# A change to a kernel

A Trainium2 kernel in Tile for eight cores. Each change is traced through the code before it is run; then its result is given, and at the end why.

## The inputs

From the reference program:

~~~python
D_MODEL = 2048
BATCH = 1
SEQ = 256
DEPTH = 1
POOL_WINDOWS = (2, 4, 8, 16)
POOL_GROUPS = 4
POOL_GROUP_DIM = D_MODEL // 16
POOL_WIDTH = POOL_GROUPS * POOL_GROUP_DIM
SB_HEAD_DIM = 128
SB_HEADS = D_MODEL // 256
SB_WIDTH = SB_HEADS * SB_HEAD_DIM
SB_BLOCK = 128
GLA_HEADS = 4
GLA_DK = D_MODEL // 16
GLA_DV = D_MODEL // 16
GLA_KEY_WIDTH = GLA_HEADS * GLA_DK
GLA_WIDTH = GLA_HEADS * GLA_DV
GLA_RANK = 16
GLA_TAU = 16.0
GLA_CHUNK = 64
N_BRANCH = 3
D_FF = ((8 * D_MODEL // 3 + 255) // 256) * 256
RMS_EPS = 1e-6
IN_WIDTHS = (POOL_WIDTH, SB_WIDTH, SB_WIDTH, SB_WIDTH,
             GLA_KEY_WIDTH, GLA_KEY_WIDTH, GLA_WIDTH, GLA_WIDTH, GLA_RANK,
             N_BRANCH * D_MODEL)
IN_COLS = POOL_WIDTH + 3 * SB_WIDTH + 2 * GLA_KEY_WIDTH + 2 * GLA_WIDTH + GLA_RANK + N_BRANCH * D_MODEL
kernel_name = "hybrid_pool_stickbreak_gla_gated"
_first_inputs = setup_float32
_narrow_inputs = setup_float32
~~~

The reference program's inputs, by name, type and shape, before any split over the cores:

~~~text
x: bfloat16 [1, 256, 2048]
c: bfloat16 [1, 2048]
w_ada: bfloat16 [1, 2048, 12288]
b_ada: bfloat16 [1, 12288]
g_norm1: bfloat16 [1, 2048]
w_in: bfloat16 [1, 2048, 11792]
w_pool: bfloat16 [1, 4, 128, 128]
pool_scale: bfloat16 [1, 4, 128]
sb_q_gain: bfloat16 [1, 128]
sb_k_gain: bfloat16 [1, 128]
gla_w_a2: bfloat16 [1, 16, 512]
gla_b_a2: bfloat16 [1, 512]
gla_out_gain: bfloat16 [1, 128]
w_br_pool: bfloat16 [1, 512, 2048]
w_br_sb: bfloat16 [1, 1024, 2048]
w_br_gla: bfloat16 [1, 512, 2048]
w_out: bfloat16 [1, 2048, 2048]
g_norm2: bfloat16 [1, 2048]
w_ff_gate: bfloat16 [1, 2048, 5632]
w_ff_up: bfloat16 [1, 2048, 5632]
w_ff_down: bfloat16 [1, 5632, 2048]
~~~

## The kernel

This version passes the check below. Parts that the changes do not touch are left out, as marked.

~~~python
import numpy as np
import ml_dtypes
from concourse import mybir, bass
import concourse.replica_groups as rg
BF = mybir.dt.bfloat16
F32 = mybir.dt.float32
U8 = mybir.dt.uint8
AF = mybir.ActivationFunctionType
OP = mybir.AluOpType
P = 128
D = 2048
KT = 16
FF = 704
EPS = 1e-6
LEVELS = (64, 32, 16, 8, 4, 2, 1)
RSP = float(P ** -0.5)
def input_shard_spec():
    return {}
def _consts():
    j = np.arange(P)[:, None]
    i = np.arange(P)[None, :]
    lower = (j > i).astype(np.uint8)
# ... lines 23 to 46 left out
def kernel(tc, ins, outs):
# ... lines 48 to 61 left out
    def after(a, b):
        tc.add_manual_dep(a.ins, b.ins.name,
                          mybir.DependencyInfo(mybir.DependencyClass.Sync, mybir.DependencyReason.DATA), reason="order")
    def wload(dst, src, depth=3, gate=None):
        i_ = nc.sync.dma_start(out=dst, in_=src)
        if gate is not None:
            after(i_, gate)
        elif len(last) >= depth:
            after(i_, last[-depth])
        last.append(i_)
        return i_
    def kload(dst, src, parts=2, gate=None):
        v = src.rearrange("(k p) c -> p k c", p=P)
        n = dst.shape[1] // parts
        for h in range(parts):
            wload(dst[:, h * n:(h + 1) * n, :], v[:, h * n:(h + 1) * n, :], gate=gate if h == 0 else None)
    with tc.sbuf_pool(name="w", bufs=1) as wp, tc.sbuf_pool(name="s", bufs=1) as sp, \
            tc.psum_pool(name="ps", bufs=8) as pp:
        def ps(name, shape=None, dt=F32):
            return pp.tile(shape or [P, 512], dt, name=name, tag="p", bufs=8)
        def w8(name, n=256):
            return wp.tile([P, KT, n], BF, name=name, tag="w8", bufs=6)
        dmy = sp.tile([P, 1], F32, name="dmy")
        dmo = sp.tile([P, 1], F32, name="dmo")
        nc.vector.memset(dmy[:], 0.0)
        def preload(f):
            nc.scalar.activation(dmo[:], dmy[:], f)
        preload(AF.Tanh)
        stg = sp.tile([P, P], BF, name="stg")
        nc.vector.memset(stg[:], 0.0)
        cst8 = sp.tile([P, 4 * P], U8, name="cst8")
# ... lines 93 to 97 left out
        ones = sp.tile([P, P], BF, name="ones")
        nc.vector.memset(ones[:], 1.0)
        mhalf = sp.tile([P, 2], F32, name="mhalf")
# ... lines 101 to 111 left out
        wa_own = sp.tile([P, 2, 16], BF, name="wa_own")
# ... lines 113 to 116 left out
        for t in range(2):
            xt_ = sp.tile([P, D], BF, name=f"x{t}", tag=f"e{t}")
            wload(xt_[:], x[t * P:(t + 1) * P, :])
            xt.append(xt_)
        wada = {}
        def load_ada(j, parts=2):
            wada[j] = w8(f"wada{j}")
            kload(wada[j][:], w_ada[:, bass.ds(pid * 256 + j * D, 256)], parts)
# ... lines 125 to 132 left out
        mod = sp.tile([P, 12], F32, name="mod")
        m1f = sp.tile([P, 20], F32, name="m1")
        m1 = m1f[:].bitcast(BF)
        m1rf = sp.tile([P, 8, 20], F32, name="m1r")
        m1r = m1rf[:].bitcast(BF)
        g4 = sp.tile([P, 4, 256], BF, name="g4")
        sg = sp.tile([P, 256], BF, name="sg")
        qk = sp.tile([P, 2, 256], F32, name="qk")
        snd = sp.tile([P, 256], F32, name="snd", tag="k1", bufs=2)
        vn = sp.tile([P, 2, 256], BF, name="vn")
        snv = sp.tile([P, 256], BF, name="snv")
        ys = [sp.tile([P, 256], BF, name=f"ys{i}") for i in range(2)]
        yr = [sp.tile([P, 8, 256], BF, name=f"yr{i}") for i in range(2)]
        ms = [sp.tile([P, 2, P], BF, name=f"ms{t}") for t in range(2)]
        mr = [sp.tile([P, 8, 2, P], BF, name=f"mr{t}") for t in range(2)]
        XW = (129, 130)
        xsf = [sp.tile([P, XW[t]], F32, name=f"xs{t}") for t in range(2)]
        xs = [b[:].bitcast(BF) for b in xsf]
        xrf = [sp.tile([P, 8, XW[t]], F32, name=f"xr{t}") for t in range(2)]
        xr = [b[:].bitcast(BF) for b in xrf]
        os_ = [sp.tile([P, 256], BF, name=f"os{t}") for t in range(2)]
        or_ = [mr[t][:].rearrange("p r c f -> p r (c f)") for t in range(2)]
        fr = [yr[t][:].rearrange("p r f -> p (r f)").rearrange("p (c r f) -> p c r f", c=2, r=8) for t in range(2)]
        wblk = {}
        def load_blk(name, off, width=P):
            if width == 256:
                wblk[name] = w8(name)
                kload(wblk[name][:], w_in[:, bass.ds(off, width)])
            else:
                wblk[name] = wp.tile([P, KT, width], BF, name=f"w_{name}", tag="w4", bufs=6)
                kload(wblk[name][:], w_in[:, bass.ds(off, width)])
        wA = w8("wA", 272)
        wA_src = w_in[:, bass.ds(pid // 4 * 256 + (1 - hb * par) * (hb * 1024 + par * 512 + 3584), 256)].rearrange("(k p) c -> p k c", p=P)
        pmat = sp.tile([P, 384], BF, name="pmat")
        parc = sp.tile([P, 2], F32, name="parc")
        wa2 = sp.tile([16, P], BF, name="wa2")
        ba2 = sp.tile([1, P], BF, name="ba2")
        wpool = sp.tile([P, P], BF, name="wpool")
        nc.sync.dma_start(out=wa2[:], in_=ins["gla_w_a2"][0][:, bass.ds(pg * 128, 128)])
        nc.sync.dma_start(out=ba2[:], in_=ins["gla_b_a2"][:, bass.ds(pg * 128, 128)])
        nc.sync.dma_start(out=parc[:], in_=par_d[bass.ds(pid, 1)].rearrange("g s t -> (g s) t"))
        wload(wA[:, 0:8, 0:256], wA_src[:, 0:8])
        wload(wA[:, 8:10, 0:256], wA_src[:, 8:10])
# ... lines 176 to 180 left out
        wload(wblk["X"][:, 8:16], wX_src[:, 8:16])
        nc.sync.dma_start(out=wpool[:], in_=ins["w_pool"][0][bass.ds(pg, 1)].rearrange("g c d -> (g c) d"))
        nc.sync.dma_start(out=pmat[:], in_=pool_d[bass.ds(pg, 1)].rearrange("g s t -> (g s) t"))
        load_blk("C", pg * 128 + par * (pg * 128 - 2560) + 5120, 256)
        xo = sp.tile([P, 2, 256], BF, name="xo")
        for j in range(2):
            load_blk(f"G{j}", pid * 256 + (5648 + j * D), 256)
        ident = sp.tile([P, P], F32, name="ident")
        identb = sp.tile([P, P], BF, name="identb")
        nc.vector.tensor_copy(out=identb[:], in_=eye8)
        nc.vector.tensor_copy(out=ident[:], in_=eye8)
        col = sp.tile([P, 40], F32, name="col")
        th = sp.tile([P, KT], F32, name="th")
        hc = sp.tile([P, KT], F32, name="hc")
        cT = sp.tile([P, KT], BF, name="cT")
        qgs = sp.tile([P, 1], F32, name="qgs")
        BAD, G1, G2, QG, KG, PSC, OG = 16, 28, 30, 32, 33, 34, 35
        def small():
            pst = ps("pst", [P, P], BF)
            nc.tensor.transpose(pst[:], stg[:], identb[:])
            nc.vector.tensor_copy(out=col[:], in_=pst[:, 0:40])
            nc.scalar.activation(th[:], col[:, 0:16], AF.Tanh, scale=0.5)
            nc.vector.tensor_scalar(out=hc[:], in0=col[:, 0:16], scalar1=0.5, scalar2=None, op0=OP.mult)
            nc.vector.scalar_tensor_tensor(out=cT[:], in0=th[:], scalar=1.0, in1=hc[:], op0=OP.add, op1=OP.mult)
            nc.vector.tensor_scalar(out=qgs[:], in0=col[:, QG:QG + 1], scalar1=RSP, scalar2=None, op0=OP.mult)
        def rsqrt_mean(buf):
            nc.gpsimd.tensor_tensor(out=buf, in0=buf, in1=mhalf[:, 0:buf.shape[-1]], op=OP.pow)
        def ada(j, dst=None):
            pm = [ps(f"pm{c}") for c in range(2)]
            for k in range(KT):
                for c in range(2):
                    mm_ = nc.tensor.matmul(pm[c][:, 0:1], wada[j][:, k, c * P:(c + 1) * P], cT[:, k:k + 1],
                                     start=(k == 0), stop=(k == KT - 1))
            dst = mod[:, 2 * j:2 * j + 2] if dst is None else dst
            for c in range(2):
                i = BAD + 2 * j + c
                w_ = nc.vector.tensor_tensor(out=dst[:, c:c + 1], in0=pm[c][:, 0:1], in1=col[:, i:i + 1], op=OP.add)
            return mm_
        shared = [m1rf[:], g4[:, 1:4], qk[:, 1], vn[:, 1]] + [b[:] for b in yr + mr + xrf]
        with tc.collective(replica_groups=[list(range(8))], shared_outs=shared, sems=18) as cc:
            sems = list(cc.sems)
            def bcast(dst, src, repeat=None, rearrange=None):
                s = sems.pop()
                inc = cc.remote_dma_broadcast_einops(dst, src, remote_sem=s, repeat=repeat, rearrange=rearrange)
                cc.wait_inc(s, inc, acquire=[dst])
            blks = [nc.cur_bb.bb]
            def swap(dst, *sends):
                s = sems.pop()
                for arm in tc.SwitchCoreId([mybir.EngineType.Pool], n=128):
                    for xor, to, src in sends:
                        peer = rg.get_cc_xor_peer_info(arm.logical, xor)
                        cc.remote_dma(to, src, remote_sem=s, pid=peer.peer_pid, routing_id=peer.peer_routing_id, dma_engine_mask=peer.peer_dma_mask)
                blks.append(nc.cur_bb.bb)
                cc.wait_inc(s, 16 * len(sends), acquire=[dst])
            def warm(n):
                pw = ps("pw")
                for _ in range(n):
                    nc.tensor.matmul(pw[:, 0:256], identb[:], identb[:].unsqueeze(1).to_broadcast([P, 2, P]), start=True, stop=True)
            ss = sp.tile([P, 2, 2], F32, name="ss")
            xns = [sp.tile([P, D], BF, name=f"xn{t}", tag=f"e{2 + t}") for t in range(2)]
            rs1 = sp.tile([P, 2], F32, name="rs1")
            xnT = sp.tile([P, KT, 256], BF, name="xnT")
            for t in range(2):
# ... lines 244 to 246 left out
                r_ = rs1[:, t:t + 1]
                nc.gpsimd.tensor_tensor(out=r_, in0=ss[:, t, 0:1], in1=ss[:, t, 1:2], op=OP.add)
                nc.gpsimd.tensor_scalar(out=r_, in0=r_, scalar1=1.0 / D, scalar2=EPS, op0=OP.mult, op1=OP.add)
                rsqrt_mean(r_)
            for t in range(2):
                nc.vector.tensor_scalar(out=xns[t][:], in0=xt[t][:], scalar1=rs1[:, t:t + 1], scalar2=None, op0=OP.mult)
            warm(12)
            small()
            cst = sp.tile([P, 17 * P], BF, name="cst")
            bits = sp.tile([P, 17 * P], U8, name="bits")
            def unpack(a, b):
                for n in range(a, b):
                    nc.vector.tensor_scalar(out=bits[:, n * P:(n + 1) * P], in0=cst8[:, n // 8 * P:(n // 8 + 1) * P],
                                            scalar1=n % 8, scalar2=1, op0=OP.logical_shift_right, op1=OP.bitwise_and)
            for t in range(2):
                nc.gpsimd.tensor_copy(out=xo[:, t, :], in_=xt[t][:, bass.ds(gpid * 256, 256)])
            for t in range(2):
                for q in range(2):
# ... lines 265 to 269 left out
                    if q == 0:
                        nc.scalar.copy(out=dst, in_=pt[:])
                    else:
                        nc.vector.tensor_copy(out=dst, in_=pt[:])
            ada(1)
            warm(8)
            nc.vector.scalar_tensor_tensor(out=m1f[:, 0:2], in0=mod[:, 2:4], scalar=1.0, in1=col[:, G1:G1 + 2], op0=OP.add, op1=OP.mult)
            m1b = nc.vector.tensor_copy(out=m1[:, 8:40], in_=wa_own[:].rearrange("p c a -> p (c a)"))
            a0w = ada(0, m1f[:, 2:4])
            after(last[gA], a0w)
            bcast(m1rf[:], m1f[:], repeat="R p f -> S p R f")
            warm(10)
            nc.gpsimd.tensor_copy(out=wA[:, :, 256:272].rearrange("p (r c) a -> p r c a", c=2), in_=m1r[:, :, 8:40].rearrange("p r (c a) -> p r c a", c=2))
            hT = sp.tile([P, KT, 256], BF, name="hT")
            who = "DADDADDADDADDADP"
            for k in range(KT):
                r, c = divmod(k, 2)
                sc, sh = m1rf[:, r, c:c + 1], m1rf[:, r, 2 + c:3 + c]
                if who[k] == "A":
                    nc.scalar.activation(hT[:, k, :], xnT[:, k, :], AF.Identity, scale=sc, bias=sh)
                else:
                    e_ = nc.vector if who[k] == "D" else nc.gpsimd
                    e_.tensor_scalar(out=hT[:, k, :], in0=xnT[:, k, :], scalar1=sc, scalar2=sh, op0=OP.mult, op1=OP.add)
            unpack(0, 17)
            nc.gpsimd.tensor_copy(out=cst[:, 0:9 * P], in_=bits[:, 0:9 * P])
            preload(AF.Softplus)
            late = sp.tile([P, 2048], F32, name="late", tag="xnT")
            x1n = late[:, 768:1280].rearrange("p (t c) -> p t c", t=2)
            v2 = sp.tile([P, 2], F32, name="v2")
            gah = sp.tile([P, 2], F32, name="gah")
            AW = (P, P + 1)
            sx2 = [sp.tile([P, 2, P], BF, name=f"sx2{t}") for t in range(2)]
            fs = [sp.tile([P, 2, 8, P], BF, name=f"fs{t}", tag=f"e{1 + 2 * t}") for t in range(2)]
            def projT(name, c, p_):
                for k in range(KT):
                    nc.tensor.matmul(p_[:, 0:256], wblk[name][:, k, c * P:(c + 1) * P], hT[:, k, :], start=(k == 0), stop=(k == KT - 1))
                    yield
# ... lines 307 to 321 left out
            def fill(n):
                for _ in range(n):
                    if next(queue, 1) == 1:
                        return
            def bc(ap, n):
                return ap.unsqueeze(1).to_broadcast([P, n, P])
            pA = [ps(f"pA{t}") for t in range(2)]
            for k in range(KT):
                for t in range(2):
                    nc.tensor.matmul(pA[t][:, 0:272], hT[:, k, t * P:(t + 1) * P], wA[:, k, :], start=(k == 0), stop=(k == KT - 1))
            lo = sp.tile([P, 2, 16], BF, name="lo")
            for t in range(2):
                nc.vector.tensor_copy(out=lo[:, t, :], in_=pA[t][:, 256:272])
            for t in range(2):
                nc.scalar.copy(out=g4[:, 0, t * P:(t + 1) * P], in_=pA[t][:, bass.ds(shb * P, P)])
            for t in range(2):
                nc.vector.tensor_copy(out=sg[:, t * P:(t + 1) * P], in_=pA[t][:, bass.ds((1 - vhb) * P, P)])
# ... lines 339 to 341 left out
            lowT = sp.tile([16, 256], BF, name="lowT")
# ... lines 343 to 353 left out
            gn = sp.tile([P, 256], BF, name="gn")
# ... lines 355 to 357 left out
            for t in range(2):
                w_ = nc.vector.tensor_copy(out=snd[:, t * P:(t + 1) * P], in_=pX1[t][:, bass.ds((1 - vpar) * P, P)])
            for t in range(2):
                nc.scalar.copy(out=qk[:, 0, t * P:(t + 1) * P], in_=pX1[t][:, bass.ds(spar * P, P)])
            ssq = sp.tile([P, 4], F32, name="ssq")
            rqk = sp.tile([P, 4], F32, name="rqk")
            sqj = sp.tile([P, P], BF, name="sqj")
            def sumsq(b):
                for t in range(2):
                    nc.scalar.activation(sqj[:], qk[:, b, t * P:(t + 1) * P], AF.Square, accum_out=ssq[:, 2 * b + t:2 * b + t + 1])
                r_ = ssq[:, 2 * b:2 * b + 2]
                nc.gpsimd.tensor_scalar(out=r_, in0=r_, scalar1=1.0 / P, scalar2=EPS, op0=OP.mult, op1=OP.add)
                rsqrt_mean(r_)
            swap(qk[:, 1], (1, qk[:, 1], snd[:]))
            sumsq(0)
            sbm = sp.tile([P, 384], BF, name="sbm")
# ... lines 374 to 376 left out
            sbn = sp.tile([P, 384], F32, name="sbn")
            nc.gpsimd.tensor_scalar(out=sbn[:], in0=sbm[:], scalar1=-1.0, scalar2=30000.0, op0=OP.add, op1=OP.mult)
            E = sp.tile([P, 2, 8, P], BF, name="E", tag="e0")
            qe = sp.tile([P, 2, 8, P], BF, name="qe", tag="e1")
            ke = sp.tile([P, 2, 8, P], BF, name="ke", tag="e2")
            gt_ = sp.tile([P, D], BF, name="gt", tag="e3")
# ... lines 383 to 396 left out
            qkg = sp.tile([P, 512], BF, name="qkg")
# ... lines 398 to 403 left out
            for b in range(2):
                src_ = ssq[:, bass.ds(2 * gpar, 2)] if b == 0 else ssq[:, bass.ds(2 - 2 * gpar, 2)]
                nc.gpsimd.tensor_copy(out=rqk[:, 2 * b:2 * b + 2], in_=src_)
            fill(25)
            qks = sp.tile([P, 2, 2, P], F32, name="qks")
            for b in range(2):
                slot = bass.ds(vpar if b == 0 else 1 - vpar, 1)
                for t in range(2):
                    nc.vector.tensor_scalar(out=qks[:, b, t, :], in0=qk[:, slot, t * P:(t + 1) * P].rearrange("p o f -> p (o f)"),
                                            scalar1=rqk[:, 2 * b + t:2 * b + t + 1], scalar2=None, op0=OP.mult)
            fill(8)
            pqT = ps("pqT")
            for t in range(2):
                nc.tensor.transpose(pqT[:, t * P:(t + 1) * P], qks[:, 0, t, :], ident[:])
            qn = sp.tile([P, 256], F32, name="qn", tag="k2", bufs=2)
            kn = sp.tile([P, 256], F32, name="kn", tag="k2", bufs=2)
            nc.vector.tensor_scalar(out=qn[:], in0=pqT[:, 0:256], scalar1=qgs[:], scalar2=None, op0=OP.mult)
            pkT = ps("pkT")
            for t in range(2):
                nc.tensor.transpose(pkT[:, t * P:(t + 1) * P], qks[:, 1, t, :], ident[:])
            nc.vector.tensor_scalar(out=kn[:], in0=pkT[:, 0:256], scalar1=col[:, KG:KG + 1], scalar2=None, op0=OP.mult)
            w_ = nc.scalar.copy(out=snv[:].rearrange("p (t f) -> p t f", t=2), in_=pC[:, :, 0:P])
            nc.vector.tensor_copy(out=vn[:, 0].rearrange("p (t f) -> p t f", t=2), in_=pC[:, :, P:256])
            swap(vn[:, 1], (1, vn[:, 1], snv[:]))
# ... lines 428 to 443 left out
            wl = wp.tile([P, KT, 896], BF, name="wl")
# ... lines 445 to 448 left out
            kload(wu[:], ins["w_ff_up"][0][:, bass.ds(pid * FF + 448, 256)])
            wd = []
            for i in range(6):
                t_ = wp.tile([P, D], BF, name=f"wd{i}", tag="w4", bufs=6)
                wd.append(t_)
                n, o = (64, 0) if i == 0 else (P, i * P - 64)
                if i == 0:
                    nc.gpsimd.memset(t_[64:P, :], 0.0)
                wload(t_[0:n, :], ins["w_ff_down"][0][bass.ds(pid * FF + o, n), :])
            load_ada(5)
            thr = sp.tile([P, 256], F32, name="thr", tag="k3")
            nc.scalar.activation(thr[:].rearrange("p (t f) -> p t f", t=2), pC[:, :, 0:P], AF.Tanh, scale=0.5)
            preload(AF.Softplus)
            sr = sp.tile([P, 256], F32, name="sr")
            nc.vector.scalar_tensor_tensor(out=sr[:].rearrange("p (t f) -> p t f", t=2), in0=thr[:].rearrange("p (t f) -> p t f", t=2), scalar=1.0,
                                           in1=pC[:, :, 0:P], op0=OP.add, op1=OP.mult)
            nc.vector.tensor_tensor(out=qe[:, 1], in0=bc(q1, 8), in1=E[:, 1], op=OP.mult)
            nc.vector.tensor_tensor(out=ke[:, 1, 0:7], in0=bc(k1, 7), in1=E[:, 1, 0:7], op=OP.mult)
            fill(8)
            sm = sp.tile([P, 2, 8, P], BF, name="sm", tag="e0")
            def scores(t):
                o = 1 if t == 0 else 0
                for h in range(2):
                    pS = ps("pS")
                    for i in range(4):
                        l = 4 * h + i
                        dst = pS[:, i * P:(i + 1) * P]
                        if l < 7:
                            nc.tensor.matmul(dst, ke[:, t, o + l, :], qe[:, t, o + l, :], start=True, stop=True)
                        else:
                            nc.tensor.matmul(dst, kg[:, t * P:(t + 1) * P], qg[:, t * P:(t + 1) * P], start=True, stop=True)
                    nc.vector.tensor_tensor(out=sm[:, t, 4 * h:4 * h + 4, :].rearrange("p l i -> p (l i)"), in0=pS[:],
# ... lines 481 to 484 left out
            spz = sp.tile([P, 384], F32, name="spz", tag="m15", bufs=2)
            lb = sp.tile([P, 384], F32, name="lb", tag="m15", bufs=2)
            lkm = sp.tile([P, 384], BF, name="lkm")
# ... lines 488 to 490 left out
            nc.vector.tensor_tensor(out=lb[:], in0=pZ[:, 0:384], in1=spz[:], op=OP.subtract)
            nc.vector.tensor_tensor(out=lb[:], in0=lb[:], in1=sbn[:], op=OP.add)
            fill(17)
            pA2 = ps("pA2")
# ... lines 495 to 497 left out
            aw = sp.tile([P, 384], BF, name="aw")
            nc.scalar.activation(aw[:], lb[:], AF.Exp)
            scores(0)
            def uv(t):
                return g4[:, bass.ds(2 - 2 * thb, 1), t * P:(t + 1) * P].rearrange("p o f -> p (o f)")
            pP = ps("pP")
            nc.tensor.matmul(pP[:, 0:256], uv(0), pmat[:, 0:256], start=True, stop=False)
            nc.tensor.matmul(pP[:, P:256], uv(1), pmat[:, 256:384], start=False, stop=True)
            plT = sp.tile([P, 256], BF, name="plT")
            nc.scalar.copy(out=plT[:], in_=pP[:, 0:256])
            sc2 = sp.tile([P, 2], F32, name="sc2")
            nc.gpsimd.tensor_tensor(out=sc2[:, 0:1], in0=col[:, PSC:PSC + 1], in1=parc[:, 0:1], op=OP.mult)
# ... lines 510 to 513 left out
            sx = sp.tile([P, P], BF, name="sx")
            nc.scalar.copy(out=sx[:], in_=pS[:, 0:P])
            fill(9)
            pY = ps("pY")
            def vnt(t):
                return vn[:, bass.ds(1 - tpar, 1), t * P:(t + 1) * P].rearrange("p o f -> p (o f)")
            nc.tensor.matmul(pY[:, 0:P], vnt(0), aw[:, 0:P], start=True, stop=True)
            nc.tensor.matmul(pY[:, P:256], vnt(0), aw[:, P:256], start=True, stop=False)
            nc.tensor.matmul(pY[:, P:256], vnt(1), aw[:, 256:384], start=False, stop=True)
            nc.scalar.copy(out=ys[0][:], in_=pY[:, 0:256])
            bcast(yr[0][:], ys[0][:], repeat="R p f -> S p R f")
            pP2 = ps("pP2")
            nc.tensor.matmul(pP2[:, 0:256], wpool[:], plT[:], start=True, stop=True)
            yp = sp.tile([P, 256], F32, name="yp", tag="k3")
            nc.vector.tensor_scalar(out=yp[:], in0=pP2[:, 0:256], scalar1=sc2[:, 0:1], scalar2=None, op0=OP.mult)
            fill(8)
            pO = ps("pO")
            for t in range(2):
                dst = pO[:, t * P:(t + 1) * P]
                for l in range(8):
                    nc.tensor.matmul(dst, sm[:, t, l, :], uv(t), start=(l == 0), stop=(l == 7 and t == 0))
                if t == 1:
                    nc.tensor.matmul(dst, sx[:], uv(0), start=False, stop=True)
            sso = sp.tile([P, 2], F32, name="sso")
            for t in range(2):
                nc.scalar.activation(sqj[:], pO[:, t * P:(t + 1) * P], AF.Square, scale=RSP, accum_out=sso[:, t:t + 1])
            nc.gpsimd.tensor_scalar(out=sso[:], in0=sso[:], scalar1=1.0 / P, scalar2=EPS, op0=OP.mult, op1=OP.add)
            rsqrt_mean(sso[:])
            yn = sp.tile([P, 256], BF, name="yn")
            for t in range(2):
                ts_ = slice(t * P, (t + 1) * P)
                nc.vector.scalar_tensor_tensor(out=yn[:, ts_], in0=pO[:, ts_], scalar=sso[:, t:t + 1], in1=sr[:, ts_], op0=OP.mult, op1=OP.mult)
            fill(20)
            pyT = ps("pyT", [P, 256], BF)
            for t in range(2):
                nc.tensor.transpose(pyT[:, t * P:(t + 1) * P], yn[:, t * P:(t + 1) * P], identb[:])
            w_ = nc.vector.scalar_tensor_tensor(out=ys[1][:], in0=pyT[:], scalar=sc2[:, 1:2], in1=yp[:], op0=OP.mult, op1=OP.add)
            after(last[gates[0]], w_)
            bcast(yr[1][:], ys[1][:], repeat="R p f -> S p R f")
            fill(1000)
            pto = ps("pto", [P, 2, 256], BF)
            for c in range(2):
                for t in range(2):
                    nc.tensor.transpose(pto[:, c, t * P:(t + 1) * P], xo[:, t, c * P:(c + 1) * P], identb[:])
            xx = sp.tile([P, 4, 256], F32, name="xx", tag="e0")
            xoT, x1T = xx[:, 0:2], xx[:, 2:4]
            nc.vector.tensor_copy(out=xoT, in_=pto[:])
            def br(t):
                tok = slice(t * P, (t + 1) * P)
                for c in range(2):
                    pb = ps("pb")
                    cs = slice(c * P, (c + 1) * P)
                    srcs = ((1, [(r, r, 0) for r in range(8)]), (0, [(12 + g, 2 * g + 1, 1) for g in range(4)]),
                            (2, [(8 + g, 2 * g, 1) for g in range(4)]))
                    for b, lst in srcs:
                        for n, (wk, r, j) in enumerate(lst):
                            nc.tensor.matmul(pb[:, b * P:(b + 1) * P], wbr[:, wk, cs], yr[j][:, r, tok], start=(n == 0), stop=(n == len(lst) - 1))
                    mg = sp.tile([P, 3, P], BF, name="mg", tag="m15", bufs=2)
                    nc.vector.scalar_tensor_tensor(out=mg[:], in0=gt[:, c, :, tok], scalar=1.0, in1=pb[:, 0:384].rearrange("p (b t) -> p b t", b=3),
                                                   op0=OP.add, op1=OP.mult)
                    nc.vector.tensor_tensor(out=mg[:, 0], in0=mg[:, 0], in1=mg[:, 1], op=OP.add)
                    w_ = nc.vector.tensor_tensor(out=ms[t][:, c, :], in0=mg[:, 0], in1=mg[:, 2], op=OP.add)
                if t:
                    after(last[gates[1]], w_)
                bcast(mr[t][:], ms[t][:], repeat="R p c f -> S p R c f")
            act = [sp.tile([P, 6, P], BF, name="act0", tag="e2"),
                   late[:, 0:384].bitcast(BF).rearrange("p (m t) -> p m t", m=6)]
            for t in range(2):
                nc.gpsimd.memset(act[t][64:P, 0, :], 0.0)
            def wo(t, c):
                tok = slice(t * P, (t + 1) * P)
                aw_ = AW[t]
                po = ps("po")
                for k in range(KT):
                    r, cc_ = divmod(k, 2)
                    nc.tensor.matmul(po[:, 0:P], wout[:, k, c * P:(c + 1) * P], mr[t][:, r, cc_, :], start=(k == 0), stop=(k == KT - 1))
                nc.vector.scalar_tensor_tensor(out=x1T[:, c, tok], in0=po[:, 0:P], scalar=gah[:, c:c + 1], in1=xoT[:, c, tok], op0=OP.mult, op1=OP.add)
                nc.scalar.activation(sx2[t][:, c], x1T[:, c, tok], AF.Square)
                nc.vector.tensor_scalar(out=xs[t][:, c * aw_:c * aw_ + P], in0=x1T[:, c, tok], scalar1=v2[:, c:c + 1], scalar2=None, op0=OP.mult)
            def wo_send(t):
                aw_ = AW[t]
                pq = ps("pq")
                for c in range(2):
                    nc.tensor.matmul(pq[:, 0:1], sx2[t][:, c, :], ones[:, 0:1], start=(c == 0), stop=(c == 1))
                w_ = nc.vector.tensor_copy(out=xsf[t][:, aw_:aw_ + 1], in_=pq[:, 0:1])
                after(last[gates[2 + t]], w_)
                bcast(xrf[t][:], xsf[t][:], repeat="R p f -> S p R f")
            br(0)
            br(1)
            ada(4)
            nc.vector.scalar_tensor_tensor(out=v2[:], in0=mod[:, 8:10], scalar=1.0, in1=col[:, G2:G2 + 2], op0=OP.add, op1=OP.mult)
            ada(2)
            nc.vector.tensor_scalar(out=gah[:], in0=mod[:, 4:6], scalar1=0.5, scalar2=None, op0=OP.mult)
            warm(1)
            wo(0, 0)
            wo(0, 1)
            wo(1, 0)
            wo_send(0)
            wo(1, 1)
            ada(3)
            for c in range(2):
                nc.vector.tensor_copy(out=xs[1][:, c * AW[1] + P:c * AW[1] + P + 1], in_=mod[:, 6 + c:7 + c])
            px1 = [ps(f"px1{t}") for t in range(2)]
            for t in range(2):
                for c in range(2):
                    nc.tensor.transpose(px1[t][:, c * P:(c + 1) * P], x1T[:, c, t * P:(t + 1) * P], ident[:])
            wo_send(1)
            def col_src(src):
                cb = sp.tile([P, P], F32, name="cb", bufs=2)
                nc.vector.tensor_copy(out=cb[:], in_=src.to_broadcast([P, P]))
                return cb
            def col_out(dst, cb):
                pc = ps("pc")
                nc.tensor.matmul(pc[:, 0:P], cb[:], ident[:], start=True, stop=True)
                nc.vector.tensor_copy(out=dst, in_=pc[:, 0:P])
            def col_bcast(dst, src):
                col_out(dst, col_src(src))
            shc = sp.tile([P, 2, 6], F32, name="shc")
            rsb = [late[:, 1536 + t * P:1664 + t * P] for t in range(2)]
            def rs2(t):
                s8 = sp.tile([P, 1], F32, name="s8", bufs=2)
                nc.vector.reduce_sum(out=s8[:], in_=xrf[t][:, :, AW[t]:AW[t] + 1].rearrange("p r o -> p (r o)"), axis=mybir.AxisListType.X)
                nc.gpsimd.tensor_scalar(out=s8[:], in0=s8[:], scalar1=1.0 / D, scalar2=EPS, op0=OP.mult, op1=OP.add)
                rsqrt_mean(s8[:])
                return s8
            def ffmm(t, lhs):
                p_ = ps("pf")
                for k in range(KT):
                    r, c = divmod(k, 2)
                    nc.tensor.matmul(p_[:, 0:AW[t]], lhs(k), xr[t][:, r, c * AW[t]:(c + 1) * AW[t]], start=(k == 0), stop=(k == KT - 1))
                return p_
            SLt = sp.tile([P, 2048], F32, name="SLt", tag="hT")
            SL = [SLt[:, t * 768:(t + 1) * 768].rearrange("p (m t) -> p m t", m=6) for t in range(2)]
            def gate_mm(t, j):
                if j < 2:
                    return ffmm(t, lambda k: wg[:, k, j * P:j * P + P])
                return ffmm(t, lambda k: wl[:, k, (j - 2) * P:(j - 1) * P])
            def gate_post(t, j, p_):
                n = 64 if j == 5 else P
                if t == 1 and j > 1:
                    nc.vector.tensor_copy(out=shc[:, 0, j:j + 1], in_=p_[:, P:P + 1])
                tg = sp.tile([P, P], F32, name="tg", bufs=3)
                nc.vector.tensor_tensor(out=tg[0:n], in0=p_[0:n, 0:P], in1=rsb[t][0:n, :], op=OP.mult)
                nc.scalar.activation(SL[t][64:P, j, :], tg[0:64], AF.Silu, bias=shc[0:64, 0, j:j + 1])
                if n == P:
                    nc.scalar.activation(SL[t][0:64, j + 1, :], tg[64:P], AF.Silu, bias=shc[64:P, 0, j:j + 1])
            def up_mm(t, m):
                if m < 4:
                    return ffmm(t, lambda k: wl[:, k, 384 + m * P:512 + m * P])
                return ffmm(t, lambda k: wu[:, k, (m - 4) * P:(m - 3) * P])
            def up_post(t, m, p_):
                a0 = 64 if m == 0 else 0
                if t == 1 and m:
                    nc.vector.tensor_copy(out=shc[:, 1, m:m + 1], in_=p_[:, P:P + 1])
                sh = shc[a0:P, 1, m:m + 1] if m else shc[a0:P, 0, 5:6]
                tu = sp.tile([P, P], F32, name="tu", bufs=5)
                nc.vector.tensor_tensor(out=tu[a0:P], in0=p_[a0:P, 0:P], in1=rsb[t][a0:P, :], op=OP.mult)
                nc.vector.scalar_tensor_tensor(out=act[t][0:P - a0, m, :], in0=tu[a0:P], scalar=sh, in1=SL[t][a0:P, m, :], op0=OP.add, op1=OP.mult)
            def down(t, c, mid=None, parts=1):
                n = P // parts
                for h in range(parts):
                    tok = slice(h * n, (h + 1) * n)
                    for q in range(2):
                        split = 2 if q == 1 and h == 1 else 1
                        pds = [ps("pd") for _ in range(split)]
                        for i in range(4):
                            s = 4 * q + i
                            pd = pds[i * split // 4]
                            for m in range(6):
                                nc.tensor.matmul(pd[:, i * n:(i + 1) * n], wd[m][:, s * 256 + c * P:s * 256 + c * P + P], act[t][:, m, tok],
                                                 start=(m == 0), stop=(m == 5))
                        if h == 0 and q == 0 and mid:
                            mid()
                        for e in range(split):
                            g = 4 // split
                            dst = fs[t][:, c, 4 * q + e * g:4 * q + e * g + g, tok]
                            src = pds[e][:, e * g * n:(e + 1) * g * n].rearrange("p (s t) -> p s t", s=g)
                            if q:
                                w_ = nc.scalar.copy(out=dst, in_=src)
                            else:
                                nc.vector.tensor_copy(out=dst, in_=src)
                    bcast(fr[t][:, c, :, tok], fs[t][:, c, :, tok], rearrange="R p S c -> S p R c")
                return w_
            dga = sp.tile([P, 2, P], BF, name="dga")
            fsum = sp.tile([P, 2, P], BF, name="fsum")
            def fin1():
                pf = ps("pfin")
                for c in range(2):
                    nc.tensor.matmul(pf[:, c * P:(c + 1) * P], fsum[:, c, :], dga[:, c, :], start=True, stop=True)
                nc.vector.tensor_tensor(out=os_[1][:], in0=pf[:, 0:256], in1=x1n[:, 1, :], op=OP.add)
                bcast(or_[1], os_[1][:], repeat="R p f -> S p R f")
            def fin0():
                pf = [ps("pfin") for _ in range(3)]
                def send(h):
                    q = slice(h * 64, h * 64 + 64)
                    nc.vector.tensor_tensor(out=os_[0][q, P:256], in0=pf[1 + h][q, 0:P], in1=x1n[q, 0, P:256], op=OP.add)
                    bcast(or_[0][q], os_[0][q], repeat="R p f -> S p R f")
                for r in range(8):
                    nc.tensor.matmul(pf[0][:, 0:P], fr[0][:, 0, r, :], dga[:, 0, :], start=(r == 0), stop=(r == 7))
                nc.vector.tensor_tensor(out=os_[0][:, 0:P], in0=pf[0][:, 0:P], in1=x1n[:, 0, 0:P], op=OP.add)
                warm(5)
                for r in range(8):
                    nc.tensor.matmul(pf[1][0:64, 0:P], fr[0][:, 1, r, 0:64], dga[:, 1, :], start=(r == 0), stop=(r == 7))
                send(0)
                warm(3)
                for r in range(8):
                    nc.tensor.matmul(pf[2][:, 0:P], fr[0][:, 1, r, :], dga[:, 1, :], start=(r == 0), stop=(r == 7))
                send(1)
            def store(t):
                st = []
                for h in range(2 - t):
                    q = slice(h * 64, h * 64 + 64) if t == 0 else slice(0, P)
                    st.append(nc.sync.dma_start(out=out[t * P + q.start:t * P + q.stop, :], in_=or_[t][q].rearrange("p r c -> p (r c)")))
                return st
            p0 = [ps("pf") for _ in range(2)]
            for q in range(4):
                for j in range(2):
                    for k in range(4 * q, 4 * q + 4):
                        r, c = divmod(k, 2)
                        nc.tensor.matmul(p0[j][:, 0:AW[0]], wg[:, k, j * P:(j + 1) * P], xr[0][:, r, c * AW[0]:(c + 1) * AW[0]],
                                         start=(k == 0), stop=(k == KT - 1))
            col_bcast(rsb[0], rs2(0)[:])
            s81 = rs2(1)
            p1 = [gate_mm(1, j) for j in range(2)]
            cb1 = col_src(s81[:])
            for j in range(2):
                nc.vector.tensor_copy(out=shc[:, 0, j:j + 1], in_=p1[j][:, P:P + 1])
            for j in range(2):
                gate_post(0, j, p0[j])
            col_out(rsb[1], cb1)
            for j in range(2):
                gate_post(1, j, p1[j])
            pg_ = {(t, j): ps("pf") for j in (2, 3, 4) for t in range(2)}
            for q in range(4):
                for j in (2, 3, 4):
                    for t in range(2):
                        for k in range(4 * q, 4 * q + 4):
                            r, c = divmod(k, 2)
                            nc.tensor.matmul(pg_[t, j][:, 0:AW[t]], wl[:, k, (j - 2) * P:(j - 1) * P], xr[t][:, r, c * AW[t]:(c + 1) * AW[t]],
                                             start=(k == 0), stop=(k == KT - 1))
            for j in (2, 3, 4):
                for t in (1, 0):
                    gate_post(t, j, pg_[t, j])
            for t in range(2):
                nc.vector.tensor_copy(out=x1n[:, t, :], in_=px1[t][:, 0:256])
            pu = {(t, j): ps("pf") for j in (5, 6) for t in range(2)}
            for q in range(4):
                for j in (5, 6):
                    for t in range(2):
                        for k in range(4 * q, 4 * q + 4):
                            r, c = divmod(k, 2)
                            nc.tensor.matmul(pu[t, j][:, 0:AW[t]], wl[:, k, (j - 2) * P:(j - 1) * P], xr[t][:, r, c * AW[t]:(c + 1) * AW[t]],
                                             start=(k == 0), stop=(k == KT - 1))
            for t in (1, 0):
                gate_post(t, 5, pu[t, 5])
                up_post(t, 0, pu[t, 5])
            for t in (1, 0):
                up_post(t, 1, pu[t, 6])
            for m in range(2, 6):
                for t in (1, 0):
                    up_post(t, m, up_mm(t, m))
            down(1, 0)
            ada(5)
            for c in range(2):
                nc.vector.tensor_scalar(out=dga[:, c, :], in0=identb[:], scalar1=mod[:, 10 + c:11 + c], scalar2=None, op0=OP.mult)
            down(1, 1)
            def presum(c):
                with nc.allow_low_precision("sum of eight bf16 partials, rounded once"):
                    nc.vector.reduce_sum(out=fsum[:, c, :], in_=fr[1][:, c].rearrange("p r t -> p t r"), axis=mybir.AxisListType.X)
            presum(0)
            down(0, 0)
            presum(1)
            lastw = down(0, 1, fin1, 2)
            store(1)
            fin0()
            store(0)
        kinds = {"InstTensorLoad", "InstMemset", "InstMatmult", "InstActivation", "InstTensorTensor", "InstTensorScalarPtr", "InstTensorCopy", "InstTensorReduce",
                 "InstRemoteDMABroadcastHostgenTriggerAnt"}
        for bb in blks:
            prev = {}
            for i_ in list(bb.instructions):
                if type(i_).__name__ not in kinds:
                    continue
                e_ = i_.engine
                if e_ in prev:
                    tc.add_manual_dep(i_, prev[e_], mybir.DependencyInfo(mybir.DependencyClass.NoSync, mybir.DependencyReason.DATA), reason="order")
                prev[e_] = i_.name
~~~

## The check

Each version is built for the chip and then run in the instruction-level simulator with its race detector on. The run must end, and the outputs must be finite and agree with the reference within bounds. A version can fail by a data race, a semaphore race, a deadlock, NaN or inf, wrong values, a read of memory that it has not written, or a refusal by the build. The simulator fills memory that was never written with NaN and refuses most reads of bytes that still belong to an earlier tile. Tile gives a tile its slot at its first write; tiles of one tag take their slots in the order in which the code first writes them, while other ready work may be reordered; a deadlock over slots is found when the kernel is built.

## Change 1, to the kernel above

~~~diff
--- before.py
+++ after.py
@@ -580,13 +580,15 @@
                    late[:, 0:384].bitcast(BF).rearrange("p (m t) -> p m t", m=6)]
             for t in range(2):
                 nc.gpsimd.memset(act[t][64:P, 0, :], 0.0)
-            def wo(t, c):
-                tok = slice(t * P, (t + 1) * P)
-                aw_ = AW[t]
+            def wo_mm(t, c):
                 po = ps("po")
                 for k in range(KT):
                     r, cc_ = divmod(k, 2)
                     nc.tensor.matmul(po[:, 0:P], wout[:, k, c * P:(c + 1) * P], mr[t][:, r, cc_, :], start=(k == 0), stop=(k == KT - 1))
+                return po
+            def wo_post(t, c, po):
+                tok = slice(t * P, (t + 1) * P)
+                aw_ = AW[t]
                 nc.vector.scalar_tensor_tensor(out=x1T[:, c, tok], in0=po[:, 0:P], scalar=gah[:, c:c + 1], in1=xoT[:, c, tok], op0=OP.mult, op1=OP.add)
                 nc.scalar.activation(sx2[t][:, c], x1T[:, c, tok], AF.Square)
                 nc.vector.tensor_scalar(out=xs[t][:, c * aw_:c * aw_ + P], in0=x1T[:, c, tok], scalar1=v2[:, c:c + 1], scalar2=None, op0=OP.mult)
@@ -605,19 +607,18 @@
             ada(2)
             nc.vector.tensor_scalar(out=gah[:], in0=mod[:, 4:6], scalar1=0.5, scalar2=None, op0=OP.mult)
             warm(1)
-            wo(0, 0)
-            wo(0, 1)
-            wo(1, 0)
+            for c in range(2):
+                wo_post(0, c, wo_mm(0, c))
+            po_ = wo_mm(1, 0)
             wo_send(0)
-            wo(1, 1)
-            ada(3)
-            for c in range(2):
-                nc.vector.tensor_copy(out=xs[1][:, c * AW[1] + P:c * AW[1] + P + 1], in_=mod[:, 6 + c:7 + c])
+            wo_post(1, 0, po_)
+            wo_post(1, 1, wo_mm(1, 1))
+            ada(3, xs[1].rearrange("p (c w) -> p c w", c=2)[:, :, P])
             px1 = [ps(f"px1{t}") for t in range(2)]
+            wo_send(1)
             for t in range(2):
                 for c in range(2):
                     nc.tensor.transpose(px1[t][:, c * P:(c + 1) * P], x1T[:, c, t * P:(t + 1) * P], ident[:])
-            wo_send(1)
             def col_src(src):
                 cb = sp.tile([P, P], F32, name="cb", bufs=2)
                 nc.vector.tensor_copy(out=cb[:], in_=src.to_broadcast([P, P]))
@@ -706,8 +707,9 @@
                 pf = [ps("pfin") for _ in range(3)]
                 def send(h):
                     q = slice(h * 64, h * 64 + 64)
-                    nc.vector.tensor_tensor(out=os_[0][q, P:256], in0=pf[1 + h][q, 0:P], in1=x1n[q, 0, P:256], op=OP.add)
+                    w_ = nc.vector.tensor_tensor(out=os_[0][q, P:256], in0=pf[1 + h][q, 0:P], in1=x1n[q, 0, P:256], op=OP.add)
                     bcast(or_[0][q], os_[0][q], repeat="R p f -> S p R f")
+                    return w_
                 for r in range(8):
                     nc.tensor.matmul(pf[0][:, 0:P], fr[0][:, 0, r, :], dga[:, 0, :], start=(r == 0), stop=(r == 7))
                 nc.vector.tensor_tensor(out=os_[0][:, 0:P], in0=pf[0][:, 0:P], in1=x1n[:, 0, 0:P], op=OP.add)
@@ -715,16 +717,15 @@
                 for r in range(8):
                     nc.tensor.matmul(pf[1][0:64, 0:P], fr[0][:, 1, r, 0:64], dga[:, 1, :], start=(r == 0), stop=(r == 7))
                 send(0)
-                warm(3)
                 for r in range(8):
                     nc.tensor.matmul(pf[2][:, 0:P], fr[0][:, 1, r, :], dga[:, 1, :], start=(r == 0), stop=(r == 7))
-                send(1)
-            def store(t):
-                st = []
-                for h in range(2 - t):
-                    q = slice(h * 64, h * 64 + 64) if t == 0 else slice(0, P)
-                    st.append(nc.sync.dma_start(out=out[t * P + q.start:t * P + q.stop, :], in_=or_[t][q].rearrange("p r c -> p (r c)")))
-                return st
+                return send(1)
+            def store(t, gate):
+                for h in range(2):
+                    q = slice(h * 64, h * 64 + 64)
+                    i_ = nc.sync.dma_start(out=out[t * P + q.start:t * P + q.stop, :], in_=or_[t][q].rearrange("p r c -> p (r c)"))
+                    if h == t:
+                        after(i_, gate)
             p0 = [ps("pf") for _ in range(2)]
             for q in range(4):
                 for j in range(2):
@@ -770,23 +771,35 @@
             for t in (1, 0):
                 up_post(t, 1, pu[t, 6])
             for m in range(2, 6):
-                for t in (1, 0):
-                    up_post(t, m, up_mm(t, m))
-            down(1, 0)
+                up_post(1, m, up_mm(1, m))
+            pd1 = [[ps("pd") for q in range(2)] for c in range(2)]
+            def down1(m):
+                for c in range(2):
+                    for q in range(2):
+                        for i in range(4):
+                            s = 4 * q + i
+                            nc.tensor.matmul(pd1[c][q][:, i * P:(i + 1) * P], wd[m][:, s * 256 + c * P:s * 256 + c * P + P], act[1][:, m, :],
+                                             start=(m == 0 and i == 0), stop=(m == 5))
+                        if m == 5:
+                            copy = nc.scalar.copy if q else nc.vector.tensor_copy
+                            copy(out=fs[1][:, c, 4 * q:4 * q + 4, :], in_=pd1[c][q][:].rearrange("p (s t) -> p s t", s=4))
+                    if m == 5:
+                        bcast(fr[1][:, c], fs[1][:, c], rearrange="R p S c -> S p R c")
+            for m in range(4):
+                up_post(0, 2 + m, up_mm(0, 2 + m))
+                for d in ((0, 1), (2, 3), (4, 5), ())[m]:
+                    down1(d)
             ada(5)
             for c in range(2):
                 nc.vector.tensor_scalar(out=dga[:, c, :], in0=identb[:], scalar1=mod[:, 10 + c:11 + c], scalar2=None, op0=OP.mult)
-            down(1, 1)
             def presum(c):
                 with nc.allow_low_precision("sum of eight bf16 partials, rounded once"):
                     nc.vector.reduce_sum(out=fsum[:, c, :], in_=fr[1][:, c].rearrange("p r t -> p t r"), axis=mybir.AxisListType.X)
-            presum(0)
-            down(0, 0)
-            presum(1)
-            lastw = down(0, 1, fin1, 2)
-            store(1)
-            fin0()
-            store(0)
+            down(0, 0, lambda: [presum(c) for c in range(2)])
+            fin1()
+            lastw = down(0, 1, None, 2)
+            store(1, lastw)
+            store(0, fin0())
         kinds = {"InstTensorLoad", "InstMemset", "InstMatmult", "InstActivation", "InstTensorTensor", "InstTensorScalarPtr", "InstTensorCopy", "InstTensorReduce",
                  "InstRemoteDMABroadcastHostgenTriggerAnt"}
         for bb in blks:
~~~

### Trace

1. Hunks in order.
 - (a) `wo` becomes `wo_mm` and `wo_post`. It touches tag "p" PSUM tiles `po`, plus x1T, sx2 and xs.
 - (b) The call order changes: `po_` is held across `wo_send(0)`. `ada(3, ...)` now writes straight into a view of `xs[1]`, and the two copies from `mod[:, 6:8]` are gone. `wo_send(1)` moves ahead of the px1 transposes.
 - (c) `send` returns its add, and one `warm(3)` goes.
 - (d) `store` always issues two half stores with an explicit gate.
 - (e) The t=1 down projection becomes `down1(m)` over four PSUM tiles `pd1`, interleaved with `up_mm(0, ..)`.
 - (f) `presum` and `fin1` are reordered.

2. Hunk (a). Does the split lose an operand? `wo_mm(t, c)` uses P, wout, mr and c; `wo_post` defines `tok` and `aw_` itself. The arithmetic is the same. For t=0 the calls are mm, post, mm, post as before. `po_` is one bank, and `pq` in `wo_send(0)` is another, so at most a few of the eight slots are live. `wo_send(0)` reads only sx2[0], xs[0] and pq, and both c halves of t=0 are posted by then. This closes on `wo_post(0, c, wo_mm(0, c))`.

3. Hunk (b), the new destination. The widths come from `XW = (129, 130)`, `AW = (P, P + 1)` and `xs = [b[:].bitcast(BF) for b in xsf]`. So xsf[1] is [128, 130] fp32 and xs[1] is [128, 260] bf16. The passing layout for t=1 has these bf16 columns:
 - c=0 data at 0..127, with its shift column at 128;
 - c=1 data at 129..256, with its shift column at 1*129 + 128 = 257;
 - the sum of squares as fp32 word 129, which is bf16 columns 258 and 259.
 The total is 260, all of it written.

4. What does `xs[1].rearrange("p (c w) -> p c w", c=2)[:, :, P]` select? With 260 columns and c=2, w is 130, not AW[1]=129. Element [c, 128] is column c*130 + 128, so c=0 gives 128 and c=1 gives 258. Inside `ada`, `dst[:, c:c + 1]` is then [128, 1] at column 128, and at column 258. The second is not 257. The view divides evenly, so the shape is legal and the build has no shape complaint to raise. The operands are also legal: VectorE reads one PSUM input and the fp32 `col`, and writes bf16 to SBUF at a 2-byte multiple.

5. Who else writes column 257? `wo_post(1, 1, ..)` writes `xs[t][:, c * aw_:c * aw_ + P]`, which is 129..256. `wo_post(1, 0, ..)` writes 0..127. `wo_send(1)` writes `xsf[t][:, aw_:aw_ + 1]`, fp32 word 129, columns 258..259. The removed copy was the only printed writer of 257. Some lines are left out and an unseen memset of xsf cannot be excluded, but no printed line initialises it. xsf[1] has its own tag with bufs=1, so no earlier tile's bytes are expected there.

6. What becomes of column 258? `ada(3)` comes first in the code and `wo_send(1)` second, both on VectorE over overlapping bytes of one tile, so Tile orders them. The fp32 sum overwrites the shift. The sum of squares is therefore right, and only the c=1 shift is lost.

7. Who reads 257? `bcast(xrf[t][:], xsf[t][:], ...)` sends all 130 words; word 128 holds columns 256 and 257, so the transfer reads never-written bytes. Downstream, `ffmm(1, ..)` and the interleaved loops use `xr[t][:, r, c * AW[t]:(c + 1) * AW[t]]`, which for c=1 is columns 129..257. Column 257 feeds output column 128 of every odd k. `shc[:, 0, j]` is taken from `p1[j][:, P:P + 1]` and goes into the Silu bias. If a hidden line had zeroed the word, the shift would be half missing and the values would be wrong.

8. Hunk (b), order. Moving `wo_send(1)` before the px1 transposes leaves x1T written first by `wo_post`. pq takes its slot before px1's first write. Nothing is added to the slot chain.

9. Hunk (e), accumulation. `start=(m == 0 and i == 0)` on bank pd1[c][q]. By the Trainium skill's PSUM page, a first_mm matmul clears the has_written bits of the whole bank over its quadrants, so i=1..3 at m=0 find clear bits and overwrite their disjoint columns, and m=1..5 add. The four groups are issued in code order on TensorE. Partitions are all 128. First trip: m=0, c=0, q=0 starts at columns 0..127; last trip: m=5 with stop, then the copy. On the has_written bits this closes.

10. Hunk (e), slots. Four pd1 tiles stay live, with one `pf` for each `up_mm(0, 2 + m)`: about five or six of eight. px1 was drained earlier into x1n. After m=5 pd1 drains before `ada(5)` needs two. act[1][:, 0..5] is finished by `up_post(1, m)` for m up to 5 before the loop, and `memset` zeroes rows 64..127 of block 0. No cycle appears.

11. Semaphores. Old fr broadcasts: down(1,0), down(1,1), down(0,0) and two in down(0,1), which is 5. New: two from down1 at m=5, one, and two, again 5. `fin1` still pops one and `fin0` two, so `sems=18` still suffices.

12. Hunks (c), (d), (f). Both presums run as `mid` of down(0,0), before `fin1`, and dga comes from `ada(5)` above. `store(1, lastw)` splits rows 128..191 and 192..255; `store(0, fin0())` waits after an earlier add. The gates point backwards in code order, so no loop forms.

13. Weighing. One fault is certain on every schedule: the stride 130 view misses column 257 of xs[1], and the t=1 broadcast reads it unwritten. The read itself is met first. The forecast is a failure by reading never-written memory, with NaN (E) as the nearest alternative label.

Verdict before the run: it reads memory that it has not written, or goes out of bounds (chance of passing: 3 in 100).

### Result

The version read memory that it had not written, or went out of bounds.

~~~text
concourse.bass_interp.WorkerFailure: Worker process crashed during simulation: 1 (exit code 1), 2 (exit code 1), 3 (exit code 1), 4 (exit code 1), 5 (exit code 1), 6 (exit code 1), 7 (exit code 1), 8 (exit code 1)
Worker 1 raised RuntimeError: Attempt to read data for sbuf tensor xs1_163 (id: 35) accessed memory that's partially uninitialized
(The other workers' errors are in this exception's `raised`, and on stderr.)
~~~

## Why change 1 failed

Another version passed the same check. Against the failing version:

~~~diff
--- before.py
+++ after.py
@@ -613,7 +613,7 @@
             wo_send(0)
             wo_post(1, 0, po_)
             wo_post(1, 1, wo_mm(1, 1))
-            ada(3, xs[1].rearrange("p (c w) -> p c w", c=2)[:, :, P])
+            ada(3, xs[1][:, 0:2 * AW[1]].rearrange("p (c w) -> p c w", c=2)[:, :, P])
             px1 = [ps(f"px1{t}") for t in range(2)]
             wo_send(1)
             for t in range(2):
@@ -779,7 +779,7 @@
                         for i in range(4):
                             s = 4 * q + i
                             nc.tensor.matmul(pd1[c][q][:, i * P:(i + 1) * P], wd[m][:, s * 256 + c * P:s * 256 + c * P + P], act[1][:, m, :],
-                                             start=(m == 0 and i == 0), stop=(m == 5))
+                                             start=(m == 0 and i == 0), stop=(m == 5 and i == 3))
                         if m == 5:
                             copy = nc.scalar.copy if q else nc.vector.tensor_copy
                             copy(out=fs[1][:, c, 4 * q:4 * q + 4, :], in_=pd1[c][q][:].rearrange("p (s t) -> p s t", s=4))
~~~

`xsf[1]` is [128, 130] fp32, by `XW = (129, 130)`, so its bf16 view `xs[1]` has 260 columns. The failing line, `xs[1].rearrange("p (c w) -> p c w", c=2)[:, :, P]`, therefore makes w = 130 and selects columns 128 and 258. The layout is built on `AW[1]` = 129, and its c=1 shift belongs at 129 + 128 = 257. `wo_post` fills 0..127 and 129..256, and `wo_send(1)` writes fp32 word 129, columns 258 and 259, over the stray shift. No printed line writes 257.

The broadcast `bcast(xrf[t][:], xsf[t][:], ...)` then reads all 130 words, and word 128 holds written column 256 beside unwritten 257. The message names tensor xs1 and says "partially uninitialized"; it does not name the reading instruction, which is likely this broadcast.

Hunk 1 cuts the view to `0:2 * AW[1]`, 258 columns, so w = 129 and the columns are 128 and 257. That is a cure. In the starting kernel the copies used `c * AW[1] + P` directly, which is what protected it.

A chip would be harmed (not run): `ffmm` reads 129..257 for c=1, so leftover bytes would replace the shift. The code decides this: a view's stride comes from the whole width it splits.

The trace in hindsight. The deciding step is 4, completed by 5: stride 130, column 258, and 257 without a printed writer. Step 7 follows it to the broadcast correctly. Step 2's "reads only" leaves out `ones`, which `wo_send(0)` also reads; nothing turns on it. Step 5 leaned on left-out lines, saying an unseen memset "cannot be excluded"; the message settles that none covers these bytes. Step 7's path into the activations is not run, since the simulation stopped at the read. Steps 9 to 12 are not settled by this failure, which likely came at `wo_send(1)`, before the down projection; the passing version keeps those parts except that its `stop` flag is narrower, so the failing `stop=(m == 5)` form is not run.

To carry over. When an edit replaces explicit column offsets by a split view of a padded buffer, divide the buffer's real width by the split count and compare that stride with the one its other writers and readers use.
